# A change to a kernel

A Trainium2 kernel in Tile for eight cores. Each change is traced through the code before it is run; then its result is given, and at the end why.

## The reference

~~~python
import math
import jax, jax.numpy as jnp
from jax import lax
import numpy as np
D_MODEL = 1024
BATCH = 1
SEQ = 256
DEPTH = 2
RET_HEADS = 4
RET_QK_DIM = D_MODEL // RET_HEADS
RET_V_DIM = 2 * RET_QK_DIM
RET_QK_TOTAL = RET_HEADS * RET_QK_DIM
RET_V_TOTAL = RET_HEADS * RET_V_DIM
RET_IN_COLS = 2 * RET_QK_TOTAL + 2 * RET_V_TOTAL
RET_CHUNK = 128
ROPE_BASE = 10000.0
CONV_WIDTH = 3
D_FF = 7 * D_MODEL // 2
N_EXPERTS = 8
TOP_K = 2
NORM_EPS = 1e-6
kernel_name = "hybrid_retention_shortconv_moe"
def _rmsnorm(x, g):
    xf = x.astype(jnp.float32)
    y = xf * lax.rsqrt(jnp.mean(xf * xf, axis=-1, keepdims=True) + NORM_EPS)
    return (y * g.astype(jnp.float32)).astype(x.dtype)
def _rotary(t, pos):
    d = t.shape[-1]
    inv_freq = ROPE_BASE ** (-jnp.arange(0, d, 2, dtype=jnp.float32) / d)
    ang = pos[:, None] * inv_freq[None, :]
    cos = jnp.cos(ang)[None, :, None, :]
    sin = jnp.sin(ang)[None, :, None, :]
    t1, t2 = t[..., : d // 2], t[..., d // 2:]
    return jnp.concatenate([t1 * cos - t2 * sin, t1 * sin + t2 * cos], axis=-1)
def _retention(xn, w_in, w_out):
    b, s, _ = xn.shape
    proj = (xn @ w_in).astype(jnp.float32)
    q = proj[..., :RET_QK_TOTAL].reshape(b, s, RET_HEADS, RET_QK_DIM)
    k = proj[..., RET_QK_TOTAL:2 * RET_QK_TOTAL].reshape(b, s, RET_HEADS, RET_QK_DIM)
    v = proj[..., 2 * RET_QK_TOTAL:2 * RET_QK_TOTAL + RET_V_TOTAL].reshape(b, s, RET_HEADS, RET_V_DIM)
    g = proj[..., 2 * RET_QK_TOTAL + RET_V_TOTAL:]
    pos = jnp.arange(s, dtype=jnp.float32)
    q = _rotary(q, pos)
    k = _rotary(k, pos) * (RET_QK_DIM ** -0.5)
    nc = s // RET_CHUNK
    def to_chunks(t):
        return t.reshape(b, nc, RET_CHUNK, RET_HEADS, t.shape[-1]).transpose(1, 0, 3, 2, 4)
    qc, kc, vc = to_chunks(q), to_chunks(k), to_chunks(v)
    log_gamma = jnp.log(1.0 - 2.0 ** (-5.0 - jnp.arange(RET_HEADS, dtype=jnp.float32)))
    idx = jnp.arange(RET_CHUNK, dtype=jnp.float32)
    diff = idx[:, None] - idx[None, :]
    causal = diff >= 0
    intra_decay = jnp.where(causal[None], jnp.exp(jnp.where(causal, diff, 0.0)[None] * log_gamma[:, None, None]), 0.0)
    q_decay = jnp.exp((idx[None, :] + 1.0) * log_gamma[:, None])
    k_decay = jnp.exp((RET_CHUNK - 1.0 - idx[None, :]) * log_gamma[:, None])
    chunk_decay = jnp.exp(RET_CHUNK * log_gamma)
    def step(state, inp):
        q_i, k_i, v_i = inp
        scores = jnp.einsum('bhid,bhjd->bhij', q_i, k_i) * intra_decay[None]
        inner = jnp.einsum('bhij,bhje->bhie', scores, v_i)
        cross = jnp.einsum('bhid,bhde->bhie', q_i * q_decay[None, :, :, None], state)
        new_state = state * chunk_decay[None, :, None, None] + jnp.einsum(
            'bhjd,bhje->bhde', k_i * k_decay[None, :, :, None], v_i)
        return new_state, inner + cross
    state0 = jnp.zeros((b, RET_HEADS, RET_QK_DIM, RET_V_DIM), jnp.float32)
    _, o = lax.scan(step, state0, (qc, kc, vc))
    o = o.transpose(1, 0, 3, 2, 4).reshape(b, s, RET_HEADS, RET_V_DIM)
    o = o * lax.rsqrt(jnp.mean(o * o, axis=-1, keepdims=True) + NORM_EPS)
    o = jax.nn.silu(g) * o.reshape(b, s, RET_V_TOTAL)
    return o.astype(xn.dtype) @ w_out
def _short_conv(xn, w_in, w_conv, w_out):
    s = xn.shape[1]
    proj = xn @ w_in
    gate_b = proj[..., :D_MODEL]
    gate_c = proj[..., D_MODEL:2 * D_MODEL]
    h = proj[..., 2 * D_MODEL:]
    u = (gate_c * h).astype(jnp.float32)
    u_pad = jnp.pad(u, ((0, 0), (CONV_WIDTH - 1, 0), (0, 0)))
    wc = w_conv.astype(jnp.float32)
    y = sum(wc[j][None, None, :] * u_pad[:, j:j + s, :] for j in range(CONV_WIDTH))
    y = gate_b.astype(jnp.float32) * y
    return y.astype(xn.dtype) @ w_out
def _swiglu(xn, w_gate, w_up, w_down):
    return (jax.nn.silu(xn @ w_gate) * (xn @ w_up)) @ w_down
def _moe_swiglu(xn, w_router, w_gate_e, w_up_e, w_down_e):
    b, s, d = xn.shape
    t = xn.reshape(b * s, d)
    logits = (t @ w_router).astype(jnp.float32)
    top_vals, top_idx = lax.top_k(logits, TOP_K)
    top_w = jax.nn.softmax(top_vals, axis=-1)
    gates = jnp.sum(jax.nn.one_hot(top_idx, N_EXPERTS, dtype=jnp.float32) * top_w[..., None], axis=1)
    out = jnp.zeros((b * s, d), jnp.float32)
    for e in range(N_EXPERTS):
        h = jax.nn.silu(t @ w_gate_e[e]) * (t @ w_up_e[e])
        out = out + gates[:, e:e + 1] * (h @ w_down_e[e]).astype(jnp.float32)
    return out.astype(xn.dtype).reshape(b, s, d)
def setup_float32(seed: int = 0) -> dict:
    key = jax.random.key(0)
    ks = jax.random.split(key, 24)
    def w(k, shape, fan_in):
        return jax.random.normal(k, shape, jnp.float32) * (fan_in ** -0.5)
    def gain(k):
        return 1.0 + 0.02 * jax.random.normal(k, (D_MODEL,), jnp.float32)
    return {
        "x": jax.random.normal(ks[0], (BATCH, SEQ, D_MODEL), jnp.float32),
        "norm_mix0": gain(ks[1]),
        "ret_w_in": w(ks[2], (D_MODEL, RET_IN_COLS), D_MODEL),
        "ret_w_out": w(ks[3], (RET_V_TOTAL, D_MODEL), RET_V_TOTAL),
        "norm_ffn0": gain(ks[4]),
        "ffn_w_gate": w(ks[5], (D_MODEL, D_FF), D_MODEL),
        "ffn_w_up": w(ks[6], (D_MODEL, D_FF), D_MODEL),
        "ffn_w_down": w(ks[7], (D_FF, D_MODEL), D_FF),
        "norm_mix1": gain(ks[8]),
        "conv_w_in": w(ks[9], (D_MODEL, 3 * D_MODEL), D_MODEL),
        "conv_w": w(ks[10], (CONV_WIDTH, D_MODEL), CONV_WIDTH),
        "conv_w_out": w(ks[11], (D_MODEL, D_MODEL), D_MODEL),
        "norm_ffn1": gain(ks[12]),
        "moe_router": w(ks[13], (D_MODEL, N_EXPERTS), D_MODEL),
        "moe_w_gate": w(ks[14], (N_EXPERTS, D_MODEL, D_FF), D_MODEL),
        "moe_w_up": w(ks[15], (N_EXPERTS, D_MODEL, D_FF), D_MODEL),
        "moe_w_down": w(ks[16], (N_EXPERTS, D_FF, D_MODEL), D_FF),
        "norm_final": gain(ks[17]),
    }
def reference_float32(x, norm_mix0, ret_w_in, ret_w_out, norm_ffn0, ffn_w_gate, ffn_w_up, ffn_w_down,
              norm_mix1, conv_w_in, conv_w, conv_w_out, norm_ffn1, moe_router, moe_w_gate,
              moe_w_up, moe_w_down, norm_final):
    mixer_params = [(norm_mix0, ret_w_in, ret_w_out), (norm_mix1, conv_w_in, conv_w, conv_w_out)]
    ffn_params = [(norm_ffn0, ffn_w_gate, ffn_w_up, ffn_w_down),
                  (norm_ffn1, moe_router, moe_w_gate, moe_w_up, moe_w_down)]
    h = x
    for i in range(DEPTH):
        mp = mixer_params[i]
        if i % 2 == 0:
            h = h + _retention(_rmsnorm(h, mp[0]), mp[1], mp[2])
        else:
            h = h + _short_conv(_rmsnorm(h, mp[0]), mp[1], mp[2], mp[3])
        fp = ffn_params[i]
        if i % 2 == 0:
            h = h + _swiglu(_rmsnorm(h, fp[0]), fp[1], fp[2], fp[3])
        else:
            h = h + _moe_swiglu(_rmsnorm(h, fp[0]), fp[1], fp[2], fp[3], fp[4])
    return _rmsnorm(h, norm_final)
_drawn_inputs = setup_float32
def setup_float32(seed=0):
    import zlib
    import numpy as np
    out = dict(_drawn_inputs(seed))
    spreads = {}
    factors = {}
    for name, (base, spread) in spreads.items():
        noise = np.random.default_rng([zlib.crc32(name.encode()), seed]).standard_normal(out[name].shape)
        drawn = base * np.exp(spread * noise) if base else spread * noise
        out[name] = __import__('jax').numpy.asarray(drawn.astype(out[name].dtype))
    for name, factor in factors.items():
        out[name] = (out[name] * factor).astype(out[name].dtype)
    return out
def setup_inputs():
    return {k: jnp.asarray(v).astype(jnp.bfloat16) for k, v in setup_float32(0).items()}
def reference(**inputs):
    out = reference_float32(**{k: v.astype(jnp.float32) for k, v in inputs.items()})
    return jax.tree.map(lambda v: v.astype(jnp.bfloat16), out)
~~~

## The kernel

This version passes the check below. Parts that the changes do not touch are left out, as marked.

~~~python
import numpy as np
import ml_dtypes
from concourse import mybir
import concourse.bass as bass
BF = mybir.dt.bfloat16
HF = mybir.dt.float16
F32 = mybir.dt.float32
I32 = mybir.dt.int32
U32 = mybir.dt.uint32
ALU = mybir.AluOpType
ACT = mybir.ActivationFunctionType
AX = mybir.AxisListType
CORES = ("core_a", "core_b", "hbm")
EPS = 1e-6
SYNC = mybir.DependencyInfo(mybir.DependencyClass.Sync, mybir.DependencyReason.DATA)
D = 1024
FF = 3584
def input_shard_spec():
    return {
        "ret_w_out": (CORES, None),
        "norm_ffn0": (CORES,),
        "ffn_w_gate": (None, CORES),
# ... lines 23 to 32 left out
def _tables():
# ... lines 34 to 39 left out
    dec = np.where(diff[None] >= 0, np.exp(np.maximum(diff, 0)[None] * lg[:, None, None]), 0.0)
    dec = np.repeat(dec, 2, axis=0).reshape(8 * 128, 256)
    hot = np.zeros((8, 128, 16), np.float32)
    for r in range(8):
# ... lines 44 to 51 left out
def kernel(tc, ins, outs):
    nc = tc.nc
    tabs = [nc.inline_tensor(t, name=f"tab{i}") for i, t in enumerate(_tables())]
    with tc.sbuf_pool(name="persist", bufs=1) as P, tc.sbuf_pool(name="big", bufs=1) as BP:
        bufs = [
            P.tile([128, 2, 8, 128], HF, name="rX"),
            P.tile([128, 2112], HF, name="gX"),
            P.tile([128, 8, 2, 128], BF, name="h3all"),
            P.tile([8, 256], BF, name="ssr"),
            P.tile([8, 256], F32, name="ss1"),
            P.tile([8, 256], F32, name="ss2"),
            P.tile([128, 8, 18], F32, name="lgr"),
# ... lines 64 to 67 left out
def _body(tc, ins, out, cc, P, BP, bufs, tabs):
    nc = tc.nc
    V, S, G, T, Y = nc.vector, nc.scalar, nc.gpsimd, nc.tensor, nc.sync
# ... lines 71 to 81 left out
    WGU = 16384
    E0 = 7 * WGU
    R4, R5, R6 = 4 * WGU, 5 * WGU, 6 * WGU
    place = {
        "wq": E0, "wro": E0 + 16384, "wfg": E0 + 20480, "wfd": E0 + 34816, "wci": E0 + 43008, "wco": E0 + 49152,
        "t1": R6, "t2": R6 + 2048, "xn": R4, "sg": R6 + 6144, "qk": R6 + 8192, "diag": R6 + 10240,
        "junk": R6 + 13312,
        "x_sb": R5, "xT": R5 + 4096, "v": R5 + 8192, "osq": R5 + 9216, "aT": R5 + 10240, "orb": R5 + 11264,
        "rope": R5 + 12288, "dec": R5 + 13312, "sT": R5 + 13824, "orow": R5 + 14592, "xo": R5 + 15104,
        "tg": E0 + 1024, "ts": E0 + 3072, "hh": E0 + 5120, "rg1": E0, "inv1": E0 + 7168, "rb1": E0 + 8192,
        "r2": E0 + 9216, "cg": E0 + 10240, "u": E0 + 11264, "yv": E0 + 12320, "yb": E0 + 13344, "yT": E0 + 14368,
        "h3s": E0 + 14880, "lgs": E0 + 15392,
        "xTo": E0 + 13344, "rg0": R6 + 4096, "inv0": R6 + 5120, "f1": R6 + 12288, "rtmp": E0 + 15488, "gfr": R4 + 4096, "hT": E0, "wd0": E0 + 16384, "wd1": E0 + 30720, "wd2": 0, "wd3": WGU, "hgf": E0 + 45056, "yt": E0 + 49152, "snd0": R4, "snd1": R4 + 3072,
    }
    def sb(shape, dt, name, bufs=1, tag=None):
        if name in place:
            return BP.tile(shape, dt, name=name, offset=place[name], tag=name, bufs=bufs)
        return P.tile(shape, dt, name=name, tag=tag or name, bufs=bufs)
    def xch(dst, src, **kw):
        sem = sems.pop(0)
        inc = cc.remote_dma_broadcast_einops(dst, src, remote_sem=sem, **kw)
        cc.wait_inc(sem, inc, acquire=[dst])
    def a2a(dst, src):
        xch(dst, src, rearrange="R P S F -> S P R F")
    def ag(dst, src):
        xch(dst, src, repeat="R p f -> S p R f")
    def ag_rows(dst, src):
        xch(dst, src, repeat="R p f -> S (R p) f")
    queue = []
    def ld(dst, src, w=6):
        i = Y.dma_start(out=dst, in_=src)
        if len(queue) >= w:
            tc.add_manual_dep(i.ins, queue[-w].name, SYNC, reason="bounded prefetch queue")
        queue.append(i.ins)
# ... lines 116 to 121 left out
    S.dma_start(out=gl0[:], in_=ins["norm_mix0"].rearrange("(k p) -> k p", p=128))
# ... lines 123 to 132 left out
    wfg = sb([128, 8, 896], BF, "wfg")
    wfd = sb([112, 4, 1024], BF, "wfd")
    wci = sb([128, 8, 384], BF, "wci")
    wco = sb([128, 1024], BF, "wco")
# ... lines 137 to 139 left out
    offs = [1024 + hd * 256, hd * 256, 2048 + pid * 256, 4096 + pid * 256]
    for j, o in enumerate(offs):
        for kh in range(2):
            Y.dma_start(out=wq[:, kh * 4:kh * 4 + 4, j * 256:(j + 1) * 256], in_=win[:, kh * 4:kh * 4 + 4, bass.ds(o, 256)])
# ... lines 144 to 155 left out
    for kk in range(4):
        ld(wfd[:, kk, :], ins["ffn_w_down"][kk * 112:(kk + 1) * 112, :], 4)
    wcs = ins["conv_w_in"].rearrange("(k p) c -> p k c", p=128)
    for j in (1, 2, 0):
# ... lines 160 to 167 left out
    def load_gu(c):
        t = BP.tile([128, 8, 2, 512], BF, name=f"wgu{c}", offset=c * WGU, tag=f"wgu{c}")
        wgu.append(t)
        for k in range(8):
            ld(t[:, k, 0, :], wgs[:, k, c * 512:(c + 1) * 512])
            ld(t[:, k, 1, :], wus[:, k, c * 512:(c + 1) * 512])
# ... lines 174 to 184 left out
    epst = sb([128, 1], F32, "epst")
    zer = sb([128, 512], BF, "zer")
    V.memset(zer[:], 0.0)
    G.memset(identf[:], 0.0)
    G.affine_select(out=identf[:], in_=identf[:], compare_op=ALU.not_equal, fill=1.0, base=0, pattern=[[-1, 128]], channel_multiplier=1)
    V.tensor_copy(ident[:], identf[:])
    V.tensor_copy(identh[:], identf[:])
    V.memset(epst[:], EPS)
    V.memset(onesf[:], 1.0)
    V.memset(ones[:], 1.0)
    V.memset(onesd[:], 1.0 / D)
    G.memset(upper[:], 0.0)
    G.affine_select(out=upper[:], in_=upper[:], compare_op=ALU.is_ge, fill=1.0, base=0, pattern=[[-1, 128]], channel_multiplier=1)
    G.iota(iota[:], pattern=[[1, 256]], base=0, channel_multiplier=0, allow_small_or_imprecise_dtypes=True)
    G.tensor_scalar(ident8[:], identf[:], 0.125, None, op0=ALU.mult)
    G.dma_start(out=gl[0:8, :], in_=ins["norm_ffn1"].rearrange("(k p) -> k p", p=128))
# ... lines 201 to 204 left out
    scr = sb([128, 1], F32, "scr")
    def rsqrt(o, i, scale=1.0):
        S.activation(o, i, ACT.Abs_reciprocal_sqrt, scale=scale, bias=epst[:])
    def preload(f):
        S.activation(scr[:], epst[:], f)
# ... lines 210 to 215 left out
    ssrow = sb([1, 256], F32, "ssrow")
    rbc = sb([128, 256], F32, "rbc")
    gfin = sb([128, 4, 1, 32], F32, "gfin")
    g8 = sb([128, 24], F32, "g8")
    rtg = sb([128, 8], F32, "rtg")
    with tc.psum_pool(name="pw", bufs=1) as PW:
        psa = tc.psum_pool(name="psa", bufs=7)
        PS = psa.__enter__()
        wt = PW.tile([128, 512], F32, name="wt")
        def ps():
            return PS.tile([128, 512], F32, name="ps", tag="ps")
        def psb():
            return PS.tile([128, 1024], BF, name="psb", tag="ps")
        def warm(n):
            for _ in range(n):
                T.matmul(wt[:], zer[:, 0:128], zer[:], start=True, stop=True)
        for _ in range(7):
            t = ps()
            T.matmul(t[:], zer[:, 0:128], zer[:], start=True, stop=True)
        ssq = sb([128, 2], F32, "ssq")
        rt = sb([128, 2], F32, "rt")
# ... lines 237 to 240 left out
        def psh():
            return PS.tile([128, 1024], HF, name="psh", tag="ps")
        preload(ACT.Abs_reciprocal_sqrt)
        warm(3)
        pts = [psh(), psh()]
        for h in range(2):
            S.activation(junk[:], x_sb[:, h, :], ACT.Square, accum_out=ssq[:, h:h + 1])
            rsqrt(rt[:, h:h + 1], ssq[:, h:h + 1], 1.0 / D)
            V.tensor_scalar(xn[:, h, :], x_sb[:, h, :], rt[:, h:h + 1], None, op0=ALU.mult)
            for k in range(8):
                T.transpose(pts[k // 4][:, (k % 4) * 256 + h * 128:(k % 4) * 256 + h * 128 + 128], xn[:, h, k * 128:(k + 1) * 128], identh[:])
            if h == 0:
                pg = psb()
                T.transpose(pg[:, 0:8], gl0[:], ident[0:8, 0:8])
                V.tensor_copy(g8[:, 0:8], pg[:, 0:8])
                warm(2)
        warm(1)
        for k in range(4):
            for kb in range(2):
                kk = kb * 4 + k
                src = pts[kb][:, k * 256:(k + 1) * 256]
                if kb:
                    S.activation(xT[:, kk, :], src, ACT.Copy, scale=g8[:, kk:kk + 1])
                else:
                    V.tensor_scalar(xT[:, kk, :], src, g8[:, kk:kk + 1], None, op0=ALU.mult)
        preload(ACT.Silu)
        diag = sb([128, 2, 256], F32, "diag")
        G.tensor_scalar(inv[:], ssq[:], 1.0 / D, EPS, op0=ALU.mult, op1=ALU.add)
        G.tensor_tensor(inv[:], inv[:], rt[:], op=ALU.mult)
        for h in range(2):
            G.tensor_scalar(diag[:, 0, h * 128:(h + 1) * 128], identf[:], rt[:, h:h + 1], None, op0=ALU.mult)
            G.tensor_scalar(diag[:, 1, h * 128:(h + 1) * 128], identf[:], inv[:, h:h + 1], None, op0=ALU.mult)
        def proj(col, pdst, c0, lo=0, hi=8):
            for i, k in list(enumerate((0, 4, 1, 5, 2, 6, 3, 7)))[lo:hi]:
                T.matmul(pdst[:, c0:c0 + 256], wq[:, k, col:col + 128], xT[:, k, :], start=(i == 0), stop=(i == 7))
        qk = sb([128, 2, 2, 256], HF, "qk")
        t1 = sb([128, 2, 256], F32, "t1")
# ... lines 278 to 280 left out
        for w in range(2):
            pq = ps()
            for dt in range(2):
                proj(w * 256 + dt * 128, pq, dt * 256)
            pv = pq[:].rearrange("p (a b) -> p a b", a=2)
            V.tensor_tensor(t1[:], pv, cos, op=ALU.mult)
            V.tensor_tensor(t2[:], pv, sin, op=ALU.mult)
            V.tensor_tensor(qk[:, w, 0, :], t1[:, 0, :], t2[:, 1, :], op=ALU.subtract)
            V.tensor_tensor(qk[:, w, 1, :], t1[:, 1, :], t2[:, 0, :], op=ALU.add)
        v = sb([128, 2, 256], HF, "v")
        pv_ = ps()
# ... lines 292 to 310 left out
        H = [slice(0, 128), slice(128, 256)]
        for h in range(2):
            po = ps()
            pos_.append(po[:, 0:256].rearrange("p (a b) -> p a b", a=2))
            for e in range(2):
                es = slice(e * 128, (e + 1) * 128)
                T.matmul(po[:, es], v[:, 0, es], sT[:, H[h]], start=True, stop=(h == 0))
                if h:
                    T.matmul(po[:, es], v[:, 1, es], sT[:, 256:384], start=False, stop=True)
            S.activation(osq[:, :, H[h]], pos_[h], ACT.Square)
        S.activation(sg[:, 0, :], pgt[0][:, 0:256], ACT.Silu)
        proj(896, pgt[1], 0, 0, 5)
# ... lines 323 to 329 left out
        for h in range(2):
            V.tensor_tensor(aT[:, :, H[h]], sg[:, :, H[h]], pos_[h], op=ALU.mult)
        preload(ACT.Abs_reciprocal_sqrt)
        sgo = sb([128, 2, 8, 128], HF, "sgo", tag="b4")
        orb = sb([128, 256], F32, "orb")
        def banks():
            return [ps(), ps()]
        def col(pp_, r):
            return pp_[r // 4][:, (r % 4) * 128:(r % 4 + 1) * 128]
        def v4(t):
            return t[:].rearrange("p (a b) -> p a b", a=4)
        def bc(t, h, n, parts=128):
            return t[0:parts, H[h]].unsqueeze(1).to_broadcast([parts, n, 128])
        pyo = [banks(), banks()]
        def out_proj(h, rs):
            for r in rs:
                for e in range(2):
                    T.matmul(col(pyo[h], r), wro[:, e, r * 128:(r + 1) * 128], aT[:, e, H[h]], start=(e == 0), stop=(e == 1))
        out_proj(0, range(8))
        out_proj(1, range(4))
        prb = ps()
        T.matmul(prb[:, 0:256], sel[:], ssr[:], start=True, stop=True)
        rsqrt(orb[:], prb[:, 0:256])
        out_proj(1, range(4, 8))
        for h in range(2):
# ... lines 355 to 360 left out
        T.transpose(ptx[:, 256:269], gl[:], ident[0:13, 0:13])
        S.copy(g8[:, 8:21], ptx[:, 256:269])
        S.copy(xTo[:], ptx[:, 0:256])
        pr = ps()
        T.matmul(pr[:], onesf[:], diag[:].rearrange("p a b -> p (a b)"), start=True, stop=True)
        rg0 = sb([128, 256], F32, "rg0")
        inv0 = sb([128, 256], F32, "inv0")
        S.activation(rg0[:], pr[:, 0:256], ACT.Copy, scale=g8[:, 16:17])
        S.copy(inv0[:], pr[:, 256:512])
        pf = ps()
        T.matmul(pf[:, 0:128], ones[0:1, :], gfr[:].rearrange("o q c -> o (q c)"), start=True, stop=True)
        S.copy(gfin[:].rearrange("p q o c -> p (q o c)"), pf[:, 0:128])
        for c in range(4, 6):
            load_gu(c)
        warm(2)
        def psum8(h):
            p = ps()
            for r in range(8):
                T.matmul(p[:, 0:128], identh[:], rX[:, h, r, :], start=(r == 0), stop=(r == 7))
            return p
        def ssum(hT_, dst_ss, h):
            S.activation(sqT[:, H[h]], hT_[:, H[h]], ACT.Square)
            p = ps()
            T.matmul(p[0:1, 0:128], onesf[:, 0:1], sqT[:, H[h]], start=True, stop=True)
            S.copy(ssrow[:, H[h]], p[0:1, 0:128])
            ag_rows(dst_ss[:, H[h]], ssrow[:, H[h]])
        def rstd(ss, h, scale, prev, r=None):
            p2 = ps()
            T.matmul(p2[:, 0:128], onesd[:], ss[:, H[h]], start=True, stop=True)
            rr = r if r is not None else sb([128, 256], F32, "rtmp")
            rsqrt(rr[:, H[h]], p2[:, 0:128])
            V.tensor_tensor(scale[:, H[h]], rr[:, H[h]], prev[:, H[h]], op=ALU.mult)
            return p2
        def res1(h):
            p = psum8(h)
            V.tensor_tensor(h1T[:, H[h]], p[:, 0:128], xTo[:, H[h]], op=ALU.add)
            V.tensor_tensor(hg[:, H[h]], h1T[:, H[h]], rg0[:, H[h]], op=ALU.mult)
            ag(gX[:, h], hg[:, H[h]])
        rg1 = sb([128, 256], F32, "rg1")
        inv1 = sb([128, 256], F32, "inv1")
        f1 = sb([128, 256], F32, "f1")
        res1(0)
# ... lines 403 to 405 left out
        ssum(h1T, ss1, 1)
        hh = sb([112, 2, 4, 128], HF, "hh")
        tgs = {}
        def gu(h, mm):
            pgu = ps()
            for j in range(2):
                m = mm * 2 + j
                for w in range(2):
                    c = w * 448 + m * 112
                    for k in range(8):
                        T.matmul(pgu[0:112, (j * 2 + w) * 128:(j * 2 + w + 1) * 128], wfg[:, k, c:c + 112], gX[:, h, k, :],
                                 start=(k == 0), stop=(k == 7))
            tgs[h, mm] = pgu[0:112, :].rearrange("p (j w f) -> p j w f", j=2, w=2)
        def act(h, mm):
            pv4 = tgs[h, mm]
            tg = sb([112, 2, 2, 128], F32, "tg")
            ts_ = sb([112, 2, 128], F32, "ts", bufs=2)
            V.tensor_tensor(tg[:].rearrange("p j w f -> p (j w) f"), pv4.rearrange("p j w f -> p (j w) f"), bc(f1, h, 4, 112), op=ALU.mult)
            S.activation(ts_[:], tg[:, :, 0, :], ACT.Silu)
            V.tensor_tensor(hh[:, h, mm * 2:mm * 2 + 2, :], ts_[:], tg[:, :, 1, :], op=ALU.mult)
        sg2 = sb([128, 2, 8, 128], HF, "sg2", tag="b4")
        def evac8(dst, py):
            S.copy(dst[:, 0:4, :], v4(py[0]))
            V.tensor_copy(dst[:, 4:8, :], v4(py[1]))
        def down_half(h, py, rs):
            for r in rs:
                for k in range(4):
                    T.matmul(col(py, r), wfd[:, k, r * 128:(r + 1) * 128], hh[:, h, k, :], start=(k == 0), stop=(k == 3))
        def down(h):
            py = banks()
            down_half(h, py, range(8))
            evac8(sg2[:, h], py)
            a2a(rX[:, h], sg2[:, h])
        def res2(h):
            p = psum8(h)
            V.tensor_tensor(h2T[:, H[h]], p[:, 0:128], h1T[:, H[h]], op=ALU.add)
            V.tensor_tensor(hg[:, H[h]], h2T[:, H[h]], rg1[:, H[h]], op=ALU.mult)
            ag(gX[:, h], hg[:, H[h]])
        gu(0, 0)
        p2s = [rstd(ss1, h, f1, inv0, rbc) for h in range(2)]
        preload(ACT.Silu)
        act(0, 0)
        for h in range(2):
            V.scalar_tensor_tensor(inv1[:, H[h]], p2s[h][:, 0:128], EPS, rbc[:, H[h]], op0=ALU.add, op1=ALU.mult)
        V.tensor_scalar(rg1[:], rbc[:], g8[:, 17:18], None, op0=ALU.mult)
        gu(0, 1)
        act(0, 1)
        gu(1, 0)
        down(0)
        act(1, 0)
        gu(1, 1)
        act(1, 1)
        preload(ACT.Abs_reciprocal_sqrt)
        res2(0)
        pyd = banks()
        down_half(1, pyd, range(0, 4))
        ssum(h2T, ss2, 0)
        down_half(1, pyd, range(4, 8))
        evac8(sg2[:, 1], pyd)
        a2a(rX[:, 1], sg2[:, 1])
        load_gu(6)
        rb1 = sb([128, 256], F32, "rb1")
        r2 = sb([128, 256], F32, "r2")
        cg = sb([128, 256], F32, "cg")
        u = sb([128, 258], F32, "u")
        yv = sb([128, 256], F32, "yv")
        yb = sb([128, 256], F32, "yb")
        yT = sb([128, 256], HF, "yT")
        G.memset(u[:, 0:2], 0.0)
        sg3 = sb([128, 2, 8, 128], HF, "sg3", tag="b4")
        def conv_in(h):
            pc = ps()
            for j in (1, 2, 0):
                for k in range(8):
                    T.matmul(pc[:, j * 128:(j + 1) * 128], wci[:, k, j * 128:(j + 1) * 128], gX[:, h, k, :], start=(k == 0), stop=(k == 7))
            return pc
        def conv_raw(h, pc):
            S.copy(cg[:, H[h]], pc[:, 128:256])
            V.tensor_tensor(cg[:, H[h]], cg[:, H[h]], pc[:, 256:384], op=ALU.mult)
        def conv_mid(h, pc):
            hs = H[h]
            b0 = h * 128
            S.activation(r2[:, hs], rb1[:, hs], ACT.Square)
            V.tensor_tensor(yb[:, hs], pc[:, 0:128], rb1[:, hs], op=ALU.mult)
            V.tensor_tensor(u[:, b0 + 2:b0 + 130], cg[:, hs], r2[:, hs], op=ALU.mult)
            V.tensor_scalar(yv[:, hs], u[:, b0 + 2:b0 + 130], g8[:, 20:21], None, op0=ALU.mult)
            V.scalar_tensor_tensor(yv[:, hs], u[:, b0 + 1:b0 + 129], g8[:, 19:20], yv[:, hs], op0=ALU.mult, op1=ALU.add)
            V.scalar_tensor_tensor(yv[:, hs], u[:, b0:b0 + 128], g8[:, 18:19], yv[:, hs], op0=ALU.mult, op1=ALU.add)
            V.tensor_tensor(yT[:, hs], yv[:, hs], yb[:, hs], op=ALU.mult)
        def conv_out(h):
            py = banks()
            for r in range(8):
                T.matmul(col(py, r), wco[:, r * 128:(r + 1) * 128], yT[:, H[h]], start=True, stop=True)
            evac8(sg3[:, h], py)
            a2a(rX[:, h], sg3[:, h])
        pcA = conv_in(0)
        conv_raw(0, pcA)
        warm(2)
        res2(1)
        rstd(ss2, 0, rb1, inv1)
        ssum(h2T, ss2, 1)
        conv_mid(0, pcA)
# ... lines 508 to 510 left out
        conv_out(0)
        rstd(ss2, 1, rb1, inv1)
        conv_mid(1, pcB)
        warm(3)
        conv_out(1)
        gown = sb([128, 1], F32, "gown")
        gj = sb([128, 8], F32, "gj")
        V.tensor_tensor(gj[:], g8[:, 8:16], hot[:, 0:8], op=ALU.mult)
        V.tensor_reduce(gown[:], gj[:], axis=AX.X, op=ALU.add)
        V.tensor_scalar(rtg[:], rtr[:], gown[:], None, op0=ALU.mult)
        for h in range(2):
            p = psum8(h)
            V.tensor_tensor(h3T[:, H[h]], p[:, 0:128], h2T[:, H[h]], op=ALU.add)
            S.activation(sqT[:, H[h]], h3T[:, H[h]], ACT.Square)
            if h == 0:
                warm(3)
        pl = ps()
        for h in range(2):
            T.matmul(pl[:, h * 9:h * 9 + 8], h3T[:, h * 128:(h + 1) * 128], rtg[:], start=True, stop=True)
        for h in range(2):
            T.matmul(pl[:, h * 9 + 8:h * 9 + 9], sqT[:, h * 128:(h + 1) * 128], onesf[:, 0:1], start=True, stop=True)
        lgs = sb([128, 18], F32, "lgs")
        V.tensor_copy(lgs[:], pl[:, 0:18])
# ... lines 534 to 542 left out
        PB = psb_.__enter__()
        def ps():
            return PB.tile([128, 512], F32, name="ps", tag="ps", bufs=2)
        def psb():
            return PB.tile([128, 1024], BF, name="psb", tag="ps", bufs=2)
        dd = [PB.tile([128, 512], F32, name=f"dd{i}") for i in range(5)]
        for t in dd:
            T.matmul(t[:], zer[:, 0:128], zer[:], start=True, stop=True)
        lg = sb([128, 18], F32, "lg")
        V.tensor_reduce(lg[:], lgr[:].rearrange("p r c -> p c r"), axis=AX.X, op=ALU.add)
        lgv = lg[:].rearrange("p (h c) -> p h c", h=2)
        rr_ = sb([128, 2, 1], F32, "rr_")
        rsqrt(rr_[:], lgv[:, :, 8:9], 1.0 / D)
        preload(ACT.Silu)
        rsd = rr_[:].rearrange("p h o -> p (h o)")
# ... lines 558 to 563 left out
        for h in range(2):
            V.max(top[:, h, :], lgv[:, h, 0:8])
        for h in range(2):
            V.max_index(tix[:, h, :], top[:, h, :], lgv[:, h, 0:8])
        V.tensor_copy(tif[:], tix[:, :, 0:2])
        V.tensor_scalar(tm[:], tif[:], hot[:, 8:9], None, op0=ALU.is_equal)
        V.tensor_tensor(mkb[:], tm[:, :, 0], tm[:, :, 1], op=ALU.add)
        pp = ps()
        T.matmul(pp[:, 4:5], ones[:], mkb[:, 0:1], start=True, stop=False, skip_group_check=True)
        T.matmul(pp[:, 4:5], ones[:], mkb[:, 1:2], start=False, stop=True, skip_group_check=True)
        T.matmul(pp[:, 0:2], upper[:], mkb[:], start=True, stop=False, skip_group_check=True)
        T.matmul(pp[:, 1:2], ones[:], mkb[:, 0:1], start=False, stop=True, skip_group_check=True)
        warm(3)
        pos = sb([128, 2], F32, "pos")
        cnt = sb([128, 1], I32, "cnt")
        mrs = sb([128, 2], F32, "mrs")
        V.tensor_tensor(mk[:], tm[:, :, 0], tm[:, :, 1], op=ALU.add)
        V.tensor_tensor(mrs[:], mk[:], rsd, op=ALU.mult)
        V.tensor_scalar(cnt[:], pp[:, 4:5], 1.0, None, op0=ALU.max)
        V.tensor_copy(pos[:], pp[:, 0:2])
        cntf = sb([128, 1], F32, "cntf")
        onehot = sb([128, 2, 256], BF, "onehot")
        for h in range(2):
            V.tensor_scalar(onehot[:, h, :], iota[:], pos[:, h:h + 1], mrs[:, h:h + 1], op0=ALU.is_equal, op1=ALU.mult)
        cntv = T.value_load(cnt[0:1, 0:1], min_val=1, max_val=256)
        sr = T.shape_register(4)
        T.move_shape([sr], [[(1, cntv)]])
        def dyn(ap):
            return ap.shape_from_register(sr)
        xs = sb([128, 8, 256], BF, "xs", tag="b4")
        for k2 in range(4):
            px = dd[k2]
            for j in range(2):
                k = k2 * 2 + j
                for h in range(2):
                    T.matmul(dyn(px[:, j * 256:(j + 1) * 256]), h3all[:, k, h, :], dyn(onehot[:, h, :]), start=(h == 0), stop=(h == 1))
            for j in range(2):
                k = k2 * 2 + j
                if k2 % 2:
                    S.activation(xs[:, k, :], px[:, j * 256:(j + 1) * 256], ACT.Copy, scale=g8[:, 8 + k:9 + k])
                else:
                    V.tensor_scalar(xs[:, k, :], px[:, j * 256:(j + 1) * 256], g8[:, 8 + k:9 + k], None, op0=ALU.mult)
        warm(2)
        wd = [sb([128, 28, 256], BF, f"wd{q}") for q in range(2)]
        hT = sb([128, 28, 256], BF, "hT")
        wds = ins["moe_w_down"][0].rearrange("(k p) d -> p k d", p=128)
        def load_wd(q):
            for k2 in range(14):
                ld(wd[q][:, k2 * 2:k2 * 2 + 2, :], wds[:, k2 * 2:k2 * 2 + 2, q * 256:(q + 1) * 256])
# ... lines 613 to 615 left out
        lj = sb([128, 8], F32, "lj")
        z = sb([128, 2], F32, "z")
        gw = sb([128, 2], F32, "gw")
        pgm = sb([128, 2, 256], BF, "pgm")
        gs = sb([128, 2, 256], BF, "gs")
        for m in range(28):
            t = dd[m % 3]
            for w in range(2):
                for k in range(8):
                    T.matmul(dyn(t[:, w * 256:(w + 1) * 256]), wgu[m // 4][:, k, w, (m % 4) * 128:(m % 4 + 1) * 128],
                             dyn(xs[:, k, :]), start=(k == 0), stop=(k == 7))
            ts_ = sb([128, 256], F32, "mts", bufs=3)
            S.activation(ts_[:], t[:, 0:256], ACT.Silu)
            V.tensor_tensor(hT[:, m, :], ts_[:], t[:, 256:512], op=ALU.mult)
            if m % 4 == 3 and m < 8:
                wd.append(sb([128, 28, 256], BF, f"wd{len(wd)}"))
                load_wd(len(wd) - 1)
            if m == 3:
                V.tensor_scalar(cntf[:], cnt[:], 128.5, None, op0=ALU.is_gt)
            if m in (4, 6):
                h = (m - 4) // 2
                V.tensor_tensor(lj[:], lgv[:, h, 0:8], hot[:, 0:8], op=ALU.mult)
                V.tensor_reduce(le[:, h:h + 1], lj[:], axis=AX.X, op=ALU.add)
            if m == 8:
                V.scalar_tensor_tensor(z[:], le[:], 2.0, top[:, :, 0], op0=ALU.mult, op1=ALU.subtract)
                V.tensor_tensor(z[:], z[:], top[:, :, 1], op=ALU.subtract)
            if m == 9:
                V.tensor_tensor(z[:], z[:], rsd, op=ALU.mult)
            if m == 11:
                S.activation(gw[:], z[:], ACT.Tanh, scale=0.5)
            if m == 13:
                V.tensor_scalar(gw[:], gw[:], 0.5, 0.5, op0=ALU.mult, op1=ALU.add)
                V.tensor_tensor(gw[:], gw[:], mk[:], op=ALU.mult)
                for h in range(2):
                    G.tensor_scalar(pgm[:, h, :], iota[:], pos[:, h:h + 1], gw[:, h:h + 1], op0=ALU.is_equal, op1=ALU.mult)
            if m == 22:
                pq = psb()
                for st in range(2):
                    for h in range(2):
                        T.transpose(pq[:, st * 256 + h * 128:st * 256 + (h + 1) * 128], pgm[:, h, st * 128:(st + 1) * 128], ident[:])
                V.tensor_copy(gs[:], pq[:, 0:512].rearrange("p (a b) -> p a b", a=2))
        preload(ACT.Abs_reciprocal_sqrt)
        hgf = sb([128, 2, 1024], BF, "hgf")
        sqs = sb([128, 2, 2], F32, "sqs")
        jk = sb([128, 3, 32], BF, "jk")
        cnt2 = sb([128, 1], I32, "cnt2")
        V.tensor_scalar(cnt2[:], cntf[:], 255.0, 1.0, op0=ALU.mult, op1=ALU.add)
        def reduce(i):
            n = (3, 1)[i]
            h4 = sb([128, n * 32 + 2], F32, f"h4{i}")
            ss = h4[:, n * 32:n * 32 + 2]
            p = ps()
            for r in range(8):
                T.matmul(p[:, 0:n * 64], ident[:], mr[i][:, r, :], start=(r == 0), stop=(r == 7))
            pv = p[:, 0:n * 64].rearrange("p (q h j) -> p q h j", q=n, h=2)
            for h in range(2):
                S.activation(jk[:, 0:n, :], pv[:, :, h, :], ACT.Square, accum_out=ss[:, h:h + 1])
            V.tensor_tensor(h4[:, 0:n * 32].bitcast(BF).rearrange("p (q h j) -> p q h j", q=n, h=2), pv,
                            gfin[:, i * 3:i * 3 + n].to_broadcast([128, n, 2, 32]), op=ALU.mult)
            ag(fin32[i], h4[:])
        def sums(i):
            n = (3, 1)[i]
            V.tensor_reduce(sqs[:, i, :], fin32[i][:, :, n * 32:n * 32 + 2].rearrange("p r h -> p h r"), axis=AX.X, op=ALU.add)
        snds = [sb([128, 8, (3, 1)[i] * 64], BF, f"snd{i}") for i in range(2)]
        def down_mm(q, ks):
            pyy = dd[3:5] if q % 2 else dd[0:2]
            for k in ks:
                for dt in range(2):
                    T.matmul(dyn(pyy[dt][:, 0:256]), wd[q][:, k, dt * 128:(dt + 1) * 128],
                             dyn(hT[:, k, :]), start=(k == 0), stop=(k == 27))
        def down_evac(q):
            pyy = dd[3:5] if q % 2 else dd[0:2]
            yt = sb([128, 2, 256], BF, "yt", bufs=2)
            S.copy(yt[:, 0, :], pyy[0][:, 0:256])
            V.tensor_copy(yt[:, 1, :], pyy[1][:, 0:256])
            return yt
        def turn(yt):
            y = sb([128, 2, 256], BF, "y", bufs=2)
            for st in range(2):
                pt = psb()
                for dt in range(2):
                    T.transpose(pt[:, dt * 128:dt * 128 + 128], yt[:, dt, st * 128:(st + 1) * 128], ident[:])
                if st:
                    S.copy(y[:, 1, :], pt[:, 0:256])
                else:
                    V.tensor_copy(y[:, 0, :], pt[:, 0:256])
            return y
        def scatter(q, y):
            snd = snds[q // 3]
            sv = snd[:, :, (q % 3) * 64:(q % 3) * 64 + 64].rearrange("p s (h j) -> p s h j", h=2)
            pos = [ps(), ps()]
            for h in range(2):
                T.matmul(pos[h][:, 0:256], ident8[:], h3all[:, 2 * q:2 * q + 2, h, :], start=True, stop=False)
            for h in range(2):
                for st in range(2):
                    T.matmul(pos[h][:, 0:256], gs[:, st, h * 128:(h + 1) * 128], y[:, st, :], start=False, stop=(st == 1))
                src = pos[h][:, 0:256].rearrange("p (s j) -> p s j", s=8)
                if h:
                    S.copy(sv[:, :, h, :], src)
                else:
                    V.tensor_copy(sv[:, :, h, :], src)
            if q >= 2:
                a2a(mr[q - 2], snd[:])
        def down3_mm(ks):
            for k in ks:
                T.matmul(dd[3][:, 0:256], hT[:, k, 0:128], wd[3][:, k, :], start=(k == 0), stop=(k == 27))
                T.matmul(dd[4][:, 0:256].shape_from_register(sr2), hT[:, k, 128:256],
                         wd[3][:, k, :].shape_from_register(sr2), start=False, stop=(k == 27), skip_group_check=True)
        down_mm(0, range(28))
        yt = down_evac(0)
        for q in range(1, 3):
            down_mm(q, range(0, 10))
            y = turn(yt)
            down_mm(q, range(10, 20))
            scatter(q - 1, y)
            down_mm(q, range(20, 28))
            yt = down_evac(q)
        sr2 = T.shape_register(4)
        T.move_shape([sr2], [[(1, T.value_load(cnt2[0:1, 0:1], min_val=1, max_val=256))]])
        T.matmul(dd[4][:, 0:256], zer[:, 0:128], zer[:, 0:256], start=True, stop=False, skip_group_check=True)
        down3_mm(range(0, 8))
        y = turn(yt)
        down3_mm(range(8, 16))
        scatter(2, y)
        down3_mm(range(16, 28))
        y = sb([128, 2, 256], BF, "y", bufs=2)
        V.tensor_copy(y[:, 0, :], dd[3][:, 0:256])
        S.copy(y[:, 1, :], dd[4][:, 0:256])
        scatter(3, y)
        reduce(0)
        reduce(1)
        sums(0)
        sums(1)
        sf = sb([128, 2], F32, "sf")
        V.tensor_tensor(sf[:], sqs[:, 0, :], sqs[:, 1, :], op=ALU.add)
        rsqrt(sf[:], sf[:], 1.0 / D)
        def final(eng, h, qs):
            q0, q1 = qs
            i = q0 // 3
            src = fin[i][:, :, (q0 - 3 * i) * 64:(q1 - 3 * i) * 64].rearrange("p r (q h j) -> p q h r j", h=2, j=32)[:, :, h]
            dst = hgf[:, h, q0 * 256:q1 * 256].rearrange("p (q r j) -> p q r j", r=8, j=32)
            if eng is S:
                S.activation(dst, src, ACT.Copy, scale=sf[:, h:h + 1])
            else:
                eng.tensor_scalar(dst, src, sf[:, h:h + 1], None, op0=ALU.mult)
        def store(eng, h, j):
            eng.dma_start(out=out[0, h * 128:(h + 1) * 128, j * 512:(j + 1) * 512], in_=hgf[:, h, j * 512:(j + 1) * 512])
        final(V, 0, (0, 2))
        store(Y, 0, 0)
        final(S, 1, (0, 2))
        store(S, 1, 0)
        for h in range(2):
            final(V, h, (2, 3))
            final(V, h, (3, 4))
            store(Y, h, 1)
        psb_.__exit__(None, None, None)
~~~

## The check

Each version is built for the chip and then run in the instruction-level simulator with its race detector on. The run must end, and the outputs must be finite and agree with the reference within bounds. A version can fail by a data race, a semaphore race, a deadlock, NaN or inf, wrong values, a read of memory that it has not written, or a refusal by the build. The simulator fills memory that was never written with NaN and refuses most reads of bytes that still belong to an earlier tile. Tile gives a tile its slot at its first write; tiles of one tag take their slots in the order in which the code first writes them, while other ready work may be reordered; a deadlock over slots is found when the kernel is built.

## Change 1, to the kernel above

~~~diff
--- before.py
+++ after.py
@@ -427,13 +427,15 @@
         def evac8(dst, py):
             S.copy(dst[:, 0:4, :], v4(py[0]))
             V.tensor_copy(dst[:, 4:8, :], v4(py[1]))
-        def down_half(h, py, rs):
-            for r in rs:
-                for k in range(4):
-                    T.matmul(col(py, r), wfd[:, k, r * 128:(r + 1) * 128], hh[:, h, k, :], start=(k == 0), stop=(k == 3))
+        def down_half(h, py, ks):
+            for r in range(8):
+                for k in ks:
+                    T.matmul(col(py, r), wfd[:, k, r * 128:(r + 1) * 128], hh[:, h, k, :], start=(k == 0 and r % 4 == 0), stop=(k == 3),
+                             skip_group_check=True)
         def down(h):
             py = banks()
-            down_half(h, py, range(8))
+            down_half(h, py, (0, 1))
+            down_half(h, py, (2, 3))
             evac8(sg2[:, h], py)
             a2a(rX[:, h], sg2[:, h])
         def res2(h):
@@ -442,25 +444,25 @@
             V.tensor_tensor(hg[:, H[h]], h2T[:, H[h]], rg1[:, H[h]], op=ALU.mult)
             ag(gX[:, h], hg[:, H[h]])
         gu(0, 0)
+        gu(0, 1)
         p2s = [rstd(ss1, h, f1, inv0, rbc) for h in range(2)]
         preload(ACT.Silu)
         act(0, 0)
-        for h in range(2):
-            V.scalar_tensor_tensor(inv1[:, H[h]], p2s[h][:, 0:128], EPS, rbc[:, H[h]], op0=ALU.add, op1=ALU.mult)
-        V.tensor_scalar(rg1[:], rbc[:], g8[:, 17:18], None, op0=ALU.mult)
-        gu(0, 1)
         act(0, 1)
         gu(1, 0)
         down(0)
         act(1, 0)
         gu(1, 1)
         act(1, 1)
+        for h in range(2):
+            V.scalar_tensor_tensor(inv1[:, H[h]], p2s[h][:, 0:128], EPS, rbc[:, H[h]], op0=ALU.add, op1=ALU.mult)
+        V.tensor_scalar(rg1[:], rbc[:], g8[:, 17:18], None, op0=ALU.mult)
         preload(ACT.Abs_reciprocal_sqrt)
+        pyd = banks()
+        down_half(1, pyd, (0, 1))
         res2(0)
-        pyd = banks()
-        down_half(1, pyd, range(0, 4))
+        down_half(1, pyd, (2, 3))
         ssum(h2T, ss2, 0)
-        down_half(1, pyd, range(4, 8))
         evac8(sg2[:, 1], pyd)
         a2a(rX[:, 1], sg2[:, 1])
         load_gu(6)
@@ -581,7 +583,7 @@
         V.tensor_tensor(mrs[:], mk[:], rsd, op=ALU.mult)
         V.tensor_scalar(cnt[:], pp[:, 4:5], 1.0, None, op0=ALU.max)
         V.tensor_copy(pos[:], pp[:, 0:2])
-        cntf = sb([128, 1], F32, "cntf")
+        cntf = sb([128, 2], F32, "cntf")
         onehot = sb([128, 2, 256], BF, "onehot")
         for h in range(2):
             V.tensor_scalar(onehot[:, h, :], iota[:], pos[:, h:h + 1], mrs[:, h:h + 1], op0=ALU.is_equal, op1=ALU.mult)
@@ -631,7 +633,9 @@
                 wd.append(sb([128, 28, 256], BF, f"wd{len(wd)}"))
                 load_wd(len(wd) - 1)
             if m == 3:
-                V.tensor_scalar(cntf[:], cnt[:], 128.5, None, op0=ALU.is_gt)
+                V.tensor_scalar(cntf[:, 0:1], cnt[:], 128.5, None, op0=ALU.is_gt)
+                V.tensor_scalar(cntf[:, 1:2], cnt[:], -2.0, 200.0, op0=ALU.mult, op1=ALU.add)
+                V.tensor_scalar(cntf[:, 1:2], cntf[:, 1:2], 1.0, None, op0=ALU.max)
             if m in (4, 6):
                 h = (m - 4) // 2
                 V.tensor_tensor(lj[:], lgv[:, h, 0:8], hot[:, 0:8], op=ALU.mult)
@@ -658,8 +662,9 @@
         hgf = sb([128, 2, 1024], BF, "hgf")
         sqs = sb([128, 2, 2], F32, "sqs")
         jk = sb([128, 3, 32], BF, "jk")
-        cnt2 = sb([128, 1], I32, "cnt2")
-        V.tensor_scalar(cnt2[:], cntf[:], 255.0, 1.0, op0=ALU.mult, op1=ALU.add)
+        cnt2 = sb([128, 2], I32, "cnt2")
+        V.tensor_scalar(cnt2[:, 0:1], cntf[:, 0:1], 255.0, 1.0, op0=ALU.mult, op1=ALU.add)
+        V.tensor_copy(cnt2[:, 1:2], cntf[:, 1:2])
         def reduce(i):
             n = (3, 1)[i]
             h4 = sb([128, n * 32 + 2], F32, f"h4{i}")
@@ -668,8 +673,15 @@
             for r in range(8):
                 T.matmul(p[:, 0:n * 64], ident[:], mr[i][:, r, :], start=(r == 0), stop=(r == 7))
             pv = p[:, 0:n * 64].rearrange("p (q h j) -> p q h j", q=n, h=2)
-            for h in range(2):
-                S.activation(jk[:, 0:n, :], pv[:, :, h, :], ACT.Square, accum_out=ss[:, h:h + 1])
+            if i == 0:
+                for h in range(2):
+                    S.activation(jk[:, 0:n, :], pv[:, :, h, :], ACT.Square, accum_out=ss[:, h:h + 1])
+            else:
+                sq_ = sb([128, 2, 64], F32, "sq_")
+                V.tensor_copy(sq_[:, 0, :], p[:, 0:64])
+                pv = sq_[:, 0, :].rearrange("p (q h j) -> p q h j", q=1, h=2)
+                V.tensor_tensor(sq_[:, 1, :], sq_[:, 0, :], sq_[:, 0, :], op=ALU.mult)
+                V.tensor_reduce(ss, sq_[:, 1, :].rearrange("p (h j) -> p h j", h=2), axis=AX.X, op=ALU.add)
             V.tensor_tensor(h4[:, 0:n * 32].bitcast(BF).rearrange("p (q h j) -> p q h j", q=n, h=2), pv,
                             gfin[:, i * 3:i * 3 + n].to_broadcast([128, n, 2, 32]), op=ALU.mult)
             ag(fin32[i], h4[:])
@@ -683,6 +695,8 @@
                 for dt in range(2):
                     T.matmul(dyn(pyy[dt][:, 0:256]), wd[q][:, k, dt * 128:(dt + 1) * 128],
                              dyn(hT[:, k, :]), start=(k == 0), stop=(k == 27))
+                if q == 2 and k > 3:
+                    T.matmul(wt[:, 0:256].shape_from_register(sr3), zer[:, 0:128], zer[:, 0:256].shape_from_register(sr3), start=True, stop=True)
         def down_evac(q):
             pyy = dd[3:5] if q % 2 else dd[0:2]
             yt = sb([128, 2, 256], BF, "yt", bufs=2)
@@ -723,16 +737,18 @@
                          wd[3][:, k, :].shape_from_register(sr2), start=False, stop=(k == 27), skip_group_check=True)
         down_mm(0, range(28))
         yt = down_evac(0)
+        sr2, sr3 = T.shape_register(4), T.shape_register(4)
+        for i, reg in enumerate((sr2, sr3)):
+            T.move_shape([reg], [[(1, T.value_load(cnt2[0:1, i:i + 1], min_val=1, max_val=256))]])
         for q in range(1, 3):
             down_mm(q, range(0, 10))
             y = turn(yt)
+            if q == 2:
+                T.matmul(dd[4][:, 0:256], zer[:, 0:128], zer[:, 0:256], start=True, stop=False, skip_group_check=True)
             down_mm(q, range(10, 20))
             scatter(q - 1, y)
             down_mm(q, range(20, 28))
             yt = down_evac(q)
-        sr2 = T.shape_register(4)
-        T.move_shape([sr2], [[(1, T.value_load(cnt2[0:1, 0:1], min_val=1, max_val=256))]])
-        T.matmul(dd[4][:, 0:256], zer[:, 0:128], zer[:, 0:256], start=True, stop=False, skip_group_check=True)
         down3_mm(range(0, 8))
         y = turn(yt)
         down3_mm(range(8, 16))
@@ -745,10 +761,11 @@
         reduce(0)
         reduce(1)
         sums(0)
+        V.tensor_scalar(sqs[:, 0, :], sqs[:, 0, :], 1.0 / D, EPS, op0=ALU.mult, op1=ALU.add)
         sums(1)
         sf = sb([128, 2], F32, "sf")
-        V.tensor_tensor(sf[:], sqs[:, 0, :], sqs[:, 1, :], op=ALU.add)
-        rsqrt(sf[:], sf[:], 1.0 / D)
+        for h in range(2):
+            S.activation(sf[:, h:h + 1], sqs[:, 1, h:h + 1], ACT.Abs_reciprocal_sqrt, scale=1.0 / D, bias=sqs[:, 0, h:h + 1])
         def final(eng, h, qs):
             q0, q1 = qs
             i = q0 // 3
@@ -760,7 +777,8 @@
                 eng.tensor_scalar(dst, src, sf[:, h:h + 1], None, op0=ALU.mult)
         def store(eng, h, j):
             eng.dma_start(out=out[0, h * 128:(h + 1) * 128, j * 512:(j + 1) * 512], in_=hgf[:, h, j * 512:(j + 1) * 512])
-        final(V, 0, (0, 2))
+        final(V, 0, (0, 1))
+        final(V, 0, (1, 2))
         store(Y, 0, 0)
         final(S, 1, (0, 2))
         store(S, 1, 0)
~~~

### Trace

1. Hunks in order.
   - `down_half` now runs all 8 output blocks for a list of `ks`. `start` is kept only at `k == 0 and r % 4 == 0`, and the group check is skipped. Banks: `py[0]`, `py[1]`.
   - `gu(0, 1)` moves ahead of `rstd`. The `inv1`/`rg1` writes move after `act(1, 1)`, so both `p2s` banks (tag `ps`, 7 slots) are held longer. `pyd` is opened before `res2(0)`.
   - `cntf` and `cnt2` grow to 2 columns. Column 1 holds max(200 - 2*cnt, 1).
   - `reduce(1)` squares on VectorE through a new tile `sq_` (512 bytes a partition).
   - `down_mm` adds `wt` matmuls sized by `sr3` for q = 2, k > 3. `sr2`/`sr3` are loaded earlier, and the zeroing of `dd[4]` moves into q = 2.
   - EPS and 1/D are folded into `sqs[:, 0, :]`, which becomes the bias of the last rsqrt. `final(V, 0, (0, 2))` is split in two.

2. Accumulation in `down_half`. Does a block without its own `start` add to stale data? Bank `py[0]` holds r = 0..3, 128 fp32 columns each. The first call with `ks = (0, 1)` issues r=0 k=0 with start, r=0 k=1, r=1 k=0 without start, and so on; r=4 k=0 starts `py[1]`. The Trainium skill's PSUM page states that a `first_mm` clears the written bits of the whole 2 KiB bank over the written quadrants, and that a later matmul without it overwrites where the bit is clear. The output covers 128 partitions, all four quadrants, so r=1, 2, 3 overwrite at k=0 and add from k=1 on.

3. Does the second call destroy the partial sums? With `ks = (2, 3)`, `k == 0` never holds, so no start is issued; r=7 k=3 adds the last term. For `pyd`, `psum8`, which runs between the halves, uses its own `ps()` bank and its start clears only that one. Could r=1 k=0 slip before r=0 k=0? Both need the same `hh[:, 1, 0, :]`, the same `wfd` slice k=0 and the same tile slot, so nothing makes the later one ready first, and the skill's TensorE page has MATMULs complete in program order. Sums are whole.

4. Operands of the halves: `hh[:, 1, 0:2]` comes from `act(1, 0)` and `hh[:, 1, 2:4]` from `act(1, 1)`; both precede `pyd`. In `down(0)`, `act(0, 0)` and `act(0, 1)` precede both calls.

5. Slots of tag `ps`: is there a cycle now that `p2s` lives longer? First writes run gu00, gu01, p2 for h=0, p2 for h=1, gu10, two banks of `down(0)`: seven. The eighth, gu11, needs gu00, released by the `tg` multiply of `act(0, 0)`, which needs only `f1` from `rstd`. `pyd` needs gu01 (released by `act(0, 1)`) and one more slot. If that is p2 for h=0, its last reader is `V.scalar_tensor_tensor(inv1[:, H[h]], p2s[h][:, 0:128], ...)`, written before `pyd` and behind `act(1, 1)`, which needs gu11, already ahead on TensorE. The `psum8` of `res2(0)` may take the other p2 slot, released by the same loop. Every release stands earlier in the program than the tile waiting for it.

6. Late `inv1`, `rg1`: who reads them first? `rg1` is first read in `res2(0)`, `inv1` in `rstd(ss2, 0, rb1, inv1)`; both come after the new writes. `rbc`, their source, is not rewritten between, since later `rstd` calls use `rtmp`. Placement: `rg1` E0 to +1024, `tg` to +3072, `ts` to +5120, `hh` to +7168, `inv1` to +8192: disjoint.

7. Cross-core overwrite of `gX[:, 0]`: can a peer's `res2(0)` broadcast land while `gu(0, 1)` still reads here? The peer's `psum8(0)` needs this core's `a2a(rX[:, 0], sg2[:, 0])`, which needs `hh[:, 0]`, which needs `gu(0, 0)` and `gu(0, 1)` finished. The exchange calls keep their order (`a2a` 0, `ag` 0, the `ss2` gather, `a2a` 1), so `sems.pop(0)` hands out the same sequence.

8. Counts. `cnt` lies in 1..256, so column 1 runs from 198 at cnt = 1, through 72 at 64, to 1 from 100 up; all lie inside `min_val=1, max_val=256`. Both `cntf` columns are written at m = 3, and both `cnt2` columns after the m loop and before the loads. The values are whole, so the int32 conversion is exact. Column 0 still gives 1 or 256.

9. `sr2, sr3` stand after `down_mm(0, ...)`. There the test `q == 2 and k > 3` is false at once, so `sr3` is not touched before it exists. `sr` is a separate register, so `dyn` keeps the token count. The Trainium skill does not say how many shape registers TensorE has; no refusal follows from the printed lines.

10. The added `wt` matmuls write bank `wt` of pool `PW`, still open, as `warm(3)` in the second phase uses it. `zer` has 512 written columns, and at most 198 are streamed. Nothing reads `wt`, and its starts clear only its own bank: 7 of 8 banks are `dd` and `ps`, and the eighth is `wt`.

11. Moved zeroing of `dd[4]`: does it erase q = 1's result or get overwritten? q = 1 accumulates in `dd[3:5]`, and `down_evac(1)` reads `dd[4]` by `V.tensor_copy(yt[:, 1, :], ...)` at the end of that trip. The zeroing stands in trip q = 2, after `down_mm(2, range(0, 10))`; Tile tracks the write after that read. q = 2 writes `dd[0:2]`, and `turn` and `scatter` use `ps`. Columns 0:256 are thus zero with bits set when `down3_mm` adds with `start=False`, and columns past `sr2` remain zero for the full copy into `y`.

12. `reduce(1)`: `sq_[:, 0, :]` is filled from `p[:, 0:64]` before both reads. Column order is h*32 + j, matching `"p (h j) -> p h j"`, and the reduce gives [128, 2] into `ss`. VectorE takes one PSUM input, then SBUF only. `pv` has q=1, h=2, j=32, matching `gfin[:, 3:4]` broadcast. The growth, 512 + 8 bytes before padding, is small, and the persist total cannot be formed as parts are left out.

13. Final scale: `sqs[:, 0]` becomes s0/D + EPS, and the activation gives 1/sqrt(s1/D + s0/D + EPS), equal to the former rsqrt with `epst`. The bias is a [128, 1] fp32 operand, legal for ScalarE. `sums(1)` writes the other half of `sqs`. The split `final` covers columns 0:256 and 256:512 of `hgf[:, 0]` from `fin[0]` columns 0:64 and 64:128, before `store(Y, 0, 0)`.

14. Weighing: no fault was met. The riskiest new access is the start-less first write of r = 1..3 and 5..7 in `down_half`, closed by `start=(k == 0 and r % 4 == 0)` issued first in each bank. What remains open is builder tolerance for a third shape register and a slightly larger persist pool. The forecast is that the version passes.

Verdict before the run: it passes the check (chance of passing: 84 in 100).

### Result

The version gave wrong values.

~~~text
AssertionError: relative error 9.818688e-02 > 2e-2
assert 0.098186876124536 < 0.02
~~~

## Trying a fix

The message gives only a relative error, 9.818688e-02 against 2e-2. The likely cause, resting on the argument of `shape_register` naming a register, is `sr2, sr3 = T.shape_register(4), T.shape_register(4)`: `sr` is also `T.shape_register(4)`. Before the change `sr2` was moved after `down_mm(2, range(20, 28))`, behind the last `dyn`, so sharing did no harm. Now both moves precede q = 1 and 2. If all three are one register, it ends holding max(200 - 2*cnt, 1), and `dyn` streams too few tokens once cnt exceeds 66: 40 of 80, or 1 of 100. Step 9 took `sr` as separate. A repair has to keep the token count intact until q = 2 ends. `sr3` is live together with `sr` and needs its own number; `sr2` can share again if moved after the last `dyn`.

~~~diff
--- before.py
+++ after.py
@@ -738,7 +738,6 @@
         down_mm(0, range(28))
         yt = down_evac(0)
-        sr2, sr3 = T.shape_register(4), T.shape_register(4)
-        for i, reg in enumerate((sr2, sr3)):
-            T.move_shape([reg], [[(1, T.value_load(cnt2[0:1, i:i + 1], min_val=1, max_val=256))]])
+        sr3 = T.shape_register(2)
+        T.move_shape([sr3], [[(1, T.value_load(cnt2[0:1, 1:2], min_val=1, max_val=256))]])
         for q in range(1, 3):
             down_mm(q, range(0, 10))
@@ -750,4 +749,6 @@
             down_mm(q, range(20, 28))
             yt = down_evac(q)
+        sr2 = T.shape_register(4)
+        T.move_shape([sr2], [[(1, T.value_load(cnt2[0:1, 0:1], min_val=1, max_val=256))]])
         down3_mm(range(0, 8))
         y = turn(yt)
~~~

`sr` keeps cnt through all `dyn` matmuls, `sr3` sizes only the `wt` fills, and `sr2` is loaded where the passing kernel loaded it. The risk is the meaning of the argument: if it is a rank, the three were already separate and the error stays, which would point to the start-less writes of `down_half`. A register number 2 that is reserved would also fail. The size of the error fits a partly cut expert output. Chance of passing: 48 in 100.

The patched version passed the check.

The values now agree, which bears out that number 4 was shared and that 2 is a separate register; the patched version was not run on a chip. The run tested a new number for `sr3` and a later move of `sr2` together, so neither is proven alone. The patch cures the fault. It gives up the early load of `sr2`, but keeps the sized `wt` matmuls. A third number for `sr2` might have kept its early load as well.

## Why change 1 failed

The argument of `T.shape_register(4)` names the register; Python names do not separate two handles made with the same number. The rule comes from the kernel's code and from the patched version's agreement with the reference. Before the change `sr` and `sr2` already shared register 4, protected only by the place of `T.move_shape([sr2], ...)`, after the last `dyn` use. A chip would likely compute the same wrong products, since the matmuls take their count from the rewritten register (not run).

The trace in hindsight. Step 9 went wrong: "`sr` is a separate register, so `dyn` keeps the token count." That was assumed from three Python names; the argument 4 was never asked about. Step 14 repeats it by speaking of "a third shape register".

The printed code gave the question. The same constant 4 stands in all three calls, while every `move_shape` is given a list of one pair, such as `[(1, cntv)]`, so 4 is not plainly a rank. Step 8 already had the values that would reach `dyn`: 72 at cnt = 64, but 1 from 100 up.

The end of step 11 took `sr2` to hold its own count in `down3_mm`, and that falls too. On a core with fewer than 100 tokens `down3_mm` streams `sr3`'s larger value into `dd[4]` where `sr2` was meant to give 1. The extra columns still come out zero there, because `hT` is zero for every token slot from 128 up, so this case alone does no harm. On a core with more than 128 tokens it streams one column where 256 were meant, and the other 255 columns stay zero where they should hold results. The patched version moves `sr2` just before `down3_mm(range(0, 8))`, so both cases are mended. The bank reasoning in steps 2 and 3 is untouched by the result.

To carry over. When a change moves or adds a write to a numbered hardware register, compare the register numbers rather than the Python names, and list every later use of the old value.
